# A change to a kernel

A Trainium2 kernel in raw Bass. Each change is traced through the code before it is run; then its result is given, and at the end why.

## The inputs

From the reference program:

~~~python
D_MODEL = 1024
BATCH = 1
SEQ = 256
DEPTH = 2
DEC_BATCH = 8
DEC_SEQ = 4
PAST_LEN = 1024
PAGE_SIZE = 128
N_HEADS = 8
N_KV = 2
HEAD_DIM = 64
GROUP = N_HEADS // N_KV
CMP_LEN = 32
CMP_STRIDE = 16
SEL_BLOCK = 64
N_SEL = 16
WINDOW = 512
Q_BLOCK = 128
ROPE_THETA = 10000.0
SSM_HEADS = 8
SSM_HEAD_DIM = 64
SSM_INNER = SSM_HEADS * SSM_HEAD_DIM
SSM_GROUPS = 2
SSM_STATE = 64
SSM_CONV = 4
SSM_CONV_DIM = SSM_INNER + 2 * SSM_GROUPS * SSM_STATE
SSM_CHUNK = 128
SC_DIM = 512
SC_WIDTH = 3
N_BRANCH = 3
BRANCH_DIM = 512
D_FF = 2816
N_EXPERTS = 8
TOP_K = 2
D_FF_EXPERT = 3584
N_DENSE = (DEPTH + 1) // 2
N_MOE = DEPTH // 2
EPS = 1e-6
NEG_INF = -1e30
FORCED_SCORE = 1e4
Q_DIM = N_HEADS * HEAD_DIM
KV_DIM = N_KV * HEAD_DIM
SPLITS = (Q_DIM, 6 * KV_DIM, 3 * N_HEADS, SSM_INNER, SSM_CONV_DIM, SSM_HEADS, SC_DIM, SC_DIM, SC_DIM, N_BRANCH * D_MODEL)
IN_DIM = sum(SPLITS)
kernel_name = 'nsa_ssd_shortconv_gated_hybrid_step'
~~~

The reference program's inputs, by name, type and shape:

~~~text
x_prompt: float32 [1, 256, 1024]
x_sample: float32 [8, 4, 1024]
cache_nsa_pages: float32 [2, 80, 128, 4, 2, 64]
cache_nsa_window: float32 [2, 8, 512, 2, 2, 64]
state_ssm: float32 [2, 8, 8, 64, 64]
state_ssm_conv: float32 [2, 8, 3, 768]
state_shortconv: float32 [2, 8, 2, 512]
page_table: int32 [8, 8]
norm_mix: float32 [2, 1024]
w_in: float32 [2, 1024, 7200]
q_norm: float32 [2, 64]
k_norm: float32 [2, 3, 64]
w_cmp: float32 [2, 2, 32, 64, 64]
ssm_conv_w: float32 [2, 4, 768]
ssm_conv_b: float32 [2, 768]
ssm_dt_bias: float32 [2, 8]
ssm_a_log: float32 [2, 8]
ssm_d: float32 [2, 8]
ssm_norm: float32 [2, 512]
sc_conv_w: float32 [2, 3, 512]
w_branch: float32 [2, 3, 512, 1024]
w_out: float32 [2, 1024, 1024]
norm_ffn: float32 [2, 1024]
ffn_w_gate: float32 [1, 1024, 2816]
ffn_w_up: float32 [1, 1024, 2816]
ffn_w_down: float32 [1, 2816, 1024]
moe_router: float32 [1, 1024, 8]
moe_w_gate: float32 [1, 8, 1024, 3584]
moe_w_up: float32 [1, 8, 1024, 3584]
moe_w_down: float32 [1, 8, 3584, 1024]
~~~

## The kernel

This version passes the check below. Parts that the changes do not touch are left out, as marked.

~~~python
import math
from contextlib import ExitStack
import numpy as np
import concourse.bass as bass
from concourse import mybir
D, DEPTH = 1024, 2
TP, NB, TD = 256, 8, 4
TS = NB * TD
T = TP + TS
PAST, PAGE, WIN = 1024, 128, 512
NPG = PAST // PAGE
NH, NKV, HD, GRP = 8, 2, 64, 4
# ... lines 13 to 17 left out
P = 128
KD = D // P
HALF = NB // 2
# ... lines 21 to 38 left out
GROUPS = [range(u, u + 2) for u in range(0, 2 * KD, 2)] + [range(u, u + 4) for u in range(2 * KD, 3 * KD, 4)]
# ... lines 40 to 68 left out
def constants():
# ... lines 70 to 72 left out
    c["eps"] = np.full((P, 1), EPS, np.float32)
    c["zero"] = np.zeros((P, 1), np.float32)
    sp = np.zeros((P, 4, P), np.float32)
# ... lines 76 to 78 left out
    c["ones"] = np.ones((P, P), np.float32)
    c["ident"] = eye
    c["head_ones"] = (i[:, None] // HD == np.arange(QT)[None, :] // (QT // 2)).astype(np.float32)
    row_b, row_g, row_r, row_t = i // 32, i // 16 % 2, i // 4 % 4, i % 4
    grp = row_b * 8 + row_g * 4 + row_t
    c["group_sum"] = (grp[:, None] == grp[None, :]).astype(np.float32)
    half = HD // 2
    inv = np.exp(np.float32(-math.log(10000.0)) * np.arange(half, dtype=np.float32) / np.float32(half)).astype(np.float32)
    pos = np.concatenate([np.arange(TP), PAST + np.tile(np.arange(TD), NB)]).astype(np.float32)
    ang = (pos[None, :] * inv[i % half][:, None]).astype(np.float32)
    c["cos"], c["sin"] = np.cos(ang).astype(np.float32), np.where(i[:, None] % HD < half, -np.sin(ang), np.sin(ang)).astype(np.float32)
    c["causal0"] = np.where(i[None, :] <= i[:, None], 0, NEG).astype(np.float32)
    c["causal1"] = np.where(np.arange(TP)[None, :] <= i[:, None] + P, 0, NEG).astype(np.float32)
# ... lines 92 to 94 left out
    c["cmp_mask"] = np.where(vis, 0, NEG).astype(np.float32).reshape(P, -1)
    c["cmp_any"] = vis.any(-1).astype(np.float32)
    tb, tt = np.arange(TS) // TD, np.arange(TS) % TD
    new = [np.where((tb[None, :] == (row_b + HALF * h)[:, None]) & (tt[None, :] <= row_t[:, None]), 0, NEG) for h in range(2)]
    c["new_mask"] = np.concatenate(new, 1).astype(np.float32)
    c["win_mask"] = np.where(np.arange(TD)[None, :] > row_t[:, None], 0, NEG).astype(np.float32)
    c["blk_idx"] = np.broadcast_to(np.arange(1, NMID + 1, dtype=np.float32), (P, NMID))
    c["upto0"] = (i[:, None] <= i[None, :]).astype(np.float32)
    c["decay_mask0"] = ((1 - c["upto0"]) * NEG).astype(np.float32)
    same = tb[:, None] == tb[None, :]
    up = np.zeros((P, TS), np.float32)
    up[:TS] = same & (tt[:, None] <= tt[None, :])
    c["upto2"] = up
    c["decay_mask2"] = ((1 - up) * NEG).astype(np.float32)
    sb = np.zeros((P, TS), np.float32)
    sb[:TS] = same
    c["same2"] = sb
    bc = np.zeros((P, NB), np.float32)
    bc[:TS] = tb[:, None] == np.arange(NB)[None, :]
    c["in_batch"] = bc
    c["iota"] = np.broadcast_to(np.arange(4 * CAP, dtype=np.float32), (P, 4 * CAP))
    c["tok_id"] = (i[:, None] + P * np.arange(3)[None, :]).astype(np.float32)
# ... lines 117 to 128 stand in the diff
for _k, _v in CONST.items():
    CONST_AT[_k] = (_n, _v.shape[1])
    _n += _v.shape[1]
N_CONST = _n
FIRST_CONST = CONST_AT["ones"][0] + CONST_AT["ones"][1]
# ... lines 134 to 142 left out
def build(nc, xT_in, consts, params, wstream, page_table, cmp_pages, slc_pages, win_kT, win_v, win_rows,
          ssm_in, conv_in, sc_in, y_out, kv_out, win_out, ssm_p_out, ssm_s_out, conv_out, sc_out, tok_rows, y_rows):
    f32, i32 = mybir.dt.float32, mybir.dt.int32
    ALU, ACT, AX = mybir.AluOpType, mybir.ActivationFunctionType, mybir.AxisListType
    V, A = nc.vector, nc.scalar
    with ExitStack() as ctx:
# ... lines 149 to 153 left out
        xn_ = sb("xn", KD * T)
        tmp_ = sb("tmp", KD * T)
        oN_ = sb("o_nsa", 4 * T)
        oS_ = sb("o_ssm", 4 * T)
# ... lines 158 to 171 left out
        def view(t, off, *dims):
            n = int(np.prod(dims))
            ap = t[:, off:off + n]
            if len(dims) == 2:
                ap = ap.rearrange("p (a b) -> p a b", b=dims[1])
            elif len(dims) == 3:
                ap = ap.rearrange("p (a b c) -> p a b c", b=dims[1], c=dims[2])
            elif len(dims) == 4:
                ap = ap.rearrange("p (a b c d) -> p a b c d", b=dims[1], c=dims[2], d=dims[3])
            return ap
        xT, xn, tmp = (view(t, 0, KD, T) for t in (xT_, xn_, tmp_))
        oN, oS, oC = (view(t, 0, 4, T) for t in (oN_, oS_, oC_))
        class Region:
            def __init__(self, at):
                self.at = at
            def __call__(self, *dims):
                ap = view(reg, self.at, *dims)
                self.at += int(np.prod(dims))
                assert self.at <= REG, self.at
                return ap
        ra = Region(0)
        qkv = ra(NQKV, T)
# ... lines 194 to 201 stand in the diff
        kx = pages[:, 3 * 4096:].rearrange("p (n k j g c) -> p n k j g c", n=2, k=2, j=JP, g=NKV)
        mx, ssum, rsum, coef = ra(2, GRP), ra(2, GRP), ra(GRP), ra(GRP)
        scratch = ra.at
        rq = view(reg, scratch, 7, T)
        qk_std = view(reg, scratch + 7 * T, 7 * TQ)
# ... lines 207 to 213 left out
        S_s = rs_(PAST + TS)
# ... lines 215 to 227 left out
        xbcp = view(tmp_, 0, 6, XBCW)
        conv_keep = view(std, 0, 6, 3 + NB * 3)
        sc_keep = view(std, 6 * (3 + NB * 3), 4, 2 + NB * 2)
# ... lines 231 to 235 left out
        xbcc = rb(6, T)
# ... lines 237 to 242 left out
        cp = rd(GRP * P)
# ... lines 244 to 250 left out
        hs = rd(NB, GRP, HD)
# ... lines 252 to 254 left out
        early_gates = view(reg, hs_at, 4, T)
# ... lines 256 to 262 left out
        xrow = view(xn_, 0, D)
        res = [view(xn_, D, D), view(oS_, 0, D), view(oC_, 0, D)]
        early, late = view(reg, 0, 3, D), view(reg, 3 * D, 3, D)
# ... lines 266 to 271 left out
        hq = [view(tmp_, r * FCH, FCH) for r in range(4)] + [view(oN_, 0, FCH), view(oN_, FCH, P)]
# ... lines 273 to 277 left out
        def C(name, rows=P):
            a, n = CONST_AT[name]
            return cst[0:rows, a:a + n]
# ... lines 281 to 284 left out
        def bc(ap, axis, n):
            a = ap.unsqueeze(axis)
            shape = list(a.shape)
            shape[axis] = n
            return a.to_broadcast(shape)
        psum = [ctx.enter_context(nc.psum_tensor(f"bank{i}", [P, 512], f32)) for i in range(8)]
        bank_full = [sem(f"bank_full{i}") for i in range(8)]
        bank_free = [sem(f"bank_free{i}") for i in range(8)]
        w_full = [sem(f"w_full{i}") for i in range(RING)]
        w_free = [sem(f"w_free{i}") for i in range(RING)]
# ... lines 295 to 303 stand in the diff
        S = {n: sem(n) for n in names}
        use_of = {}
        moe_base = [0]
        MOE_USES = 24
        assert MOE_USES % 8 == 0
        def filled(key, it=None):
            u = use_of[key]
            n = u // 8 + 1
            return bank_full[u % 8], n if it is None else it * (MOE_USES // 8) + n
# ... lines 313 to 316 left out
        def bank_of(key):
            return psum[use_of[key] % 8]
        def free(key):
            return bank_free[use_of[key] % 8]
# ... lines 321 to 344 left out
        def page_fill(eng, f, back_key):
# ... lines 346 to 348 left out
            first = (hf * HALF + 2 * int(what[3])) * NPG
# ... lines 350 to 360 left out
        def _(pe):
# ... lines 362 to 364 left out
            def bank(key):
                u = uses[0]
                uses[0] += 1
                use_of[key] = u
                if u >= 8:
                    pe.wait_ge(bank_free[u % 8], u // 8)
                return psum[u % 8], bank_full[u % 8]
# ... lines 372 to 383 left out
            def product(key, n, rhs, width=T, w=wblock):
                ps, done = bank(key)
                for k in range(n):
                    wb, release = w()
                    mm = nc.tensor.matmul(ps[:, 0:width], wb, rhs(k), start=(k == 0), stop=(k == n - 1))
                    if release is not None:
                        mm.then_inc(release, 1)
                mm.then_inc(done, 1)
# ... lines 392 to 399 left out
            def spread(key, x):
                ps, done = bank(key)
                for r in range(4):
                    mm = nc.tensor.matmul(ps[:, TQ * r:TQ * r + TQ], C("spread")[:, P * r:P * r + P], x, start=True, stop=True)
                mm.then_inc(done, 1)
            def rms_sum(l, which):
# ... lines 406 to 408 left out
                strip_sums(("ss", l, which), KD, C("ones")[:, 0:QT], square)
                pe.wait_ge(S["inv_ready"], 3 * l + 2 * which + 1)
                spread(("ssb", l, which), std_q)
            def normed_tile(k):
                pe.wait_ge(S["xn_ready"], KD + k + 1)
                return xn[:, k, :]
            ident = C("ident")
            pe.wait_ge(S["const_in"], 16)
            for l in range(DEPTH):
                rms_sum(l, 0)
                def xn_tile(k):
                    pe.wait_ge(S["xn_ready"], KD * 2 * l + k + 1)
                    return xn[:, k, :]
                product(("in", l, 0), KD, xn_tile)
                ps, done = bank(("smallP", l))
                for k in range(KD):
                    mm = nc.tensor.matmul(ps[QT * (k % 4):QT * (k % 4) + QT, 0:T], PR(l, "w_small", 32 * k, 32), xn[:, k, :],
                                          start=(k < 4), stop=(k >= 4))
                mm.then_inc(done, 1)
                product(("in", l, 1), KD, lambda k: xn[:, k, :])
                if l == 0:
                    pe.wait_ge(S["tables_in"], 16)
                pe.wait_ge(S["sT_ready"], l + 1)
                ps, done = bank(("small", l))
                for tt, (t0, n) in enumerate(TILES):
                    mm = nc.tensor.matmul(ps[0:n, 32 * tt:32 * tt + 32], tmp[:, 7, t0:t0 + n], C("stack"), start=True, stop=True)
# ... lines 435 to 450 stand in the diff
                for i in range(7):
                    pe.wait_ge(S["qksq_ready"], 7 * l + i + 1)
                    for r in range(4):
                        mm = nc.tensor.matmul(ps[QT * r:QT * r + QT, TQ * i:TQ * i + TQ], C("head_ones"),
                                              tmp[:, i, TQ * r:TQ * r + TQ], start=True, stop=True)
                mm.then_inc(done, 1)
                product(("in", l, 9), KD, lambda k: xn[:, k, :])
                def rest(i):
                    product(("rest", l, i), KD, lambda k: xn[:, k, :])
                rest(0)
                pe.wait_ge(S["qkv_ready"], l + 1)
                for tt, (t0, n) in enumerate(TILES):
                    ps, done = bank(("vt", l, tt))
                    for br in range(3):
                        mm = nc.tensor.transpose(ps[0:n, br * P:(br + 1) * P], qkv[:, 7 + br, t0:t0 + n], ident)
                    mm.then_inc(done, 1)
                pe.wait_ge(S["qkinv_ready"], l + 1)
                for r in range(4):
                    ps, done = bank(("qkb", l, r))
                    nc.tensor.matmul(ps[:, 0:7 * TQ], C("spread")[:, P * r:P * r + P], qk_std, start=True, stop=True).then_inc(done, 1)
                def compress(hf):
# ... lines 472 to 477 left out
                    for kind in range(2):
# ... lines 479 to 481 left out
                        for a in range(2):
                            for jp in range(JP):
# ... lines 484 to 487 left out
                                if a == 0 and jp == 0:
                                    for (ps, done), n in zip(out, blocks_of):
                                        zero = C("zero").to_broadcast([P, CPG * n + 1])
# ... lines 491 to 512 left out
                nc.tensor.transpose(ps[0:NCP, 0:P], vcTp[:, 0:NCP], ident).then_inc(done, 1)
# ... lines 514 to 562 left out
                pe.wait_ge(S["qbd_ready"], l + 1)
                for hf in range(2):
# ... lines 565 to 577 left out
                    pe.wait_ge(S["pc_ready"], it + 1)
                    ps, done = bank(("imp", l, hf))
                    nc.tensor.matmul(ps[:, 0:NCS], C("group_sum"), S_c[:, 0:NCS], start=True, stop=True).then_inc(done, 1)
                    ps, done = bank(("Tc", l, hf))
                    nc.tensor.transpose(ps[0:NCS, 0:P], S_c[:, 0:NCS], ident).then_inc(done, 1)
                    pe.wait_ge(S["ptc_ready"], it + 1)
# ... lines 584 to 589 left out
                    for o, br, ncol in ((1, 2, WIN), (2, 1, PAST)):
# ... lines 591 to 615 left out
                        pe.wait_ge(S["ss_exp"], 2 * it + o)
# ... lines 617 to 622 left out
                        nc.tensor.transpose(ps[0:TS, 0:P], S_s[:, ncol:ncol + TS], ident).then_inc(done, 1)
                        rest(12 + 5 * hf + 2 * o)
                        pe.wait_ge(S["pts_ready"], 2 * it + o)
# ... lines 626 to 635 left out
                    pe.wait_ge(S["orow_ready"], it + 1)
# ... lines 637 to 641 left out
                def merge_gates(q):
                    for u in GROUPS[q]:
                        product(("gate", l, u), KD, lambda k: xn[:, k, :])
# ... lines 645 to 649 left out
                pe.wait_ge(S["attn_done"], l + 1)
# ... lines 651 to 654 left out
                for c in range(NCHUNK):
# ... lines 656 to 666 left out
                        nc.tensor.matmul(ps[:, 0:w], C("ones", n), decay[0:n, part * 512:part * 512 + w],
                                         start=True, stop=True).then_inc(done, 1)
# ... lines 669 to 674 left out
                    nc.tensor.transpose(ps[0:n, 0:P], xbcc[:, 4, t0:t0 + n], ident).then_inc(done, 1)
                    for g in range(NKV):
                        ps, done = bank(("CB", cc, g))
                        gd = slice(HD * g, HD * g + HD)
                        nc.tensor.matmul(ps[0:n, 0:n], xbcc[gd, 4, t0:t0 + n], xbcc[gd, 5, t0:t0 + n],
                                         start=True, stop=True).then_inc(done, 1)
                    merge_group((3, 5, 7)[c])
                    pe.wait_ge(S["dec_ready"], cc + 1)
                    pe.wait_ge(S["xdt_ready"], cc + 1)
                    if c > 0:
                        pe.wait_ge(S["cp_ready"], 2 * l + c)
# ... lines 686 to 691 left out
                    for j in range(2):
                        for g in range(NKV):
                            for h2 in range(2):
                                hh = g * GRP + 2 * j + h2
# ... lines 696 to 710 left out
                    pe.wait_ge(S["btok_ready"], cc + 1)
                    if c < 2:
# ... lines 713 to 719 left out
                        merge_group((4, 6)[c])
                        if c == 0:
                            pe.wait_ge(S["h_ready"], 2 * l + 1)
# ... lines 723 to 728 stand in the diff
                                    mm = nc.tensor.matmul(ps[HD * g:HD * g + HD, 256 * i:256 * i + 256],
# ... lines 730 to 736 stand in the diff
                pe.wait_ge(S["inv_ready"], 3 * l + 2)
                spread(("yb", l), std_q)
                product(("gate", l, GROUPS[9][1]), KD, lambda k: xn[:, k, :])
                pe.wait_ge(S["oS_ready"], l + 1)
                for u in GROUPS[8]:
                    product(("proj", l, u), 4, lambda k: oS[:, k, :])
                for u in GROUPS[9][2:]:
                    product(("gate", l, u), KD, lambda k: xn[:, k, :])
                for u in GROUPS[9]:
                    product(("proj", l, u), 4, lambda k: oS[:, k, :])
                pe.wait_ge(S["merged_ready"], l + 1)
                for m in range(KD):
                    product(("o", l, m), KD, lambda k: merged[:, k, :])
                rms_sum(l, 1)
                if l == 0:
                    for f in range(NFD):
                        product(("fg", f), KD, normed_tile if f == 0 else lambda k: xn[:, k, :])
                        product(("fu", f), KD, lambda k: xn[:, k, :])
                    pe.wait_ge(*released(("fu", NFD - 1)))
                    for m in range(KD):
                        product(("fd", m), NFD, lambda k: h[:, k, :])
            ps, done = bank(("routerP",))
            for k in range(KD):
                pe.wait_ge(S["xn_ready"], KD * (2 * DEPTH - 1) + k + 1)
                mm = nc.tensor.matmul(ps[QT * (k % 4):QT * (k % 4) + QT, 0:T], PR(k // 4, "router", QT * (k % 4), QT), xn[:, k, :],
# ... lines 762 to 765 left out
            for tt, (t0, n) in enumerate(TILES):
                mm = nc.tensor.matmul(ps[0:n, NE * tt:NE * tt + NE], rT[:, t0:t0 + n], C("stack")[:, 0:NE], start=True, stop=True)
            mm.then_inc(done, 1)
            for tt, (t0, n) in enumerate(TILES):
                for hf in range(2):
                    ps, done = bank(("xtk", tt, hf))
                    for k in range(4):
                        mm = nc.tensor.transpose(ps[0:n, k * P:(k + 1) * P], xn[:, 4 * hf + k, t0:t0 + n], ident)
# ... lines 774 to 776 left out
            for tt, (t0, n) in enumerate(TILES):
                nc.tensor.matmul(ps[:, 0:NE], C("ones", n), mask[0:n, tt, :], start=(tt == 0), stop=(tt == 2))
# ... lines 779 to 781 left out
                    nc.tensor.matmul(o, C("ones")[:, 0:n], mask[:, t2, :], start=(t2 == 0), stop=False)
                mm = nc.tensor.matmul(o, C("before", n)[:, 0:n], mask[0:n, tt, :], start=(tt == 0), stop=True)
# ... lines 784 to 819 left out
                        mm = nc.tensor.transpose(ps[:, (k - k0) * CAP:(k - k0 + 1) * CAP], xrow[0:CAP, c0:c0 + P], C("ident", CAP)[:, 0:CAP])
# ... lines 821 to 967 left out
        def _(pool):
            pool.dma_start(ptab[0:1, :], page_table).then_inc(S["ptab_in"], 16)
            pool.wait_ge(S["ptab_in"], 16)
            def fill(f):
# ... lines 972 to 981 left out
                pool.dma_start(view(pages, at, HALF, WIN),
                             win_kT[l, :, hf * HALF:(hf + 1) * HALF, :]).then_inc(fill_at[f][1], 16)
                for bi in range(HALF):
                    pool.dma_start(view(pages, at + 2048 + bi * 512, 4, P),
# ... lines 986 to 997 left out
            for l in range(DEPTH):
# ... lines 999 to 1012 left out
                pool.dma_start(hs, ssm_in[l]).then_inc(S["hs_in"], 16)
                if l == 0:
                    for f in FILLS[10:13]:
# ... lines 1016 to 1022 stand in the diff
            pool.wait_ge(S["win_done"], 32)
            nc.gpsimd.memset(turn[:, :], 0.0).then_inc(S["turn_ready"], 1)
            pool.wait_ge(S["turn_ready"], 1)
# ... lines 1026 to 1047 left out
        def _(act):
# ... lines 1049 to 1053 left out
            def copy(out, in_):
                return A.activation(out, in_, ACT.Copy)
            def evac(key, out, cols, rows=P, name=None):
# ... lines 1057 to 1061 left out
                copy(out, src).then_inc(free(key), 1)
            def evac_cmp(key, out, prompt=None):
                act.wait_ge(*filled(key))
                ps = bank_of(key)
                last = copy(out, ps[:, 1:2 * (NCS + 1) + 1].rearrange("p (b c) -> p b c", b=2)[:, :, 0:NCS])
# ... lines 1067 to 1069 left out
            def signal(name):
                marks[0] += 1
                k = marks[0] % MARKS
                A.activation(mark[0:1, k:k + 1], eps[0:1, :], ACT.Copy).then_inc(S[name], 1)
            eps = C("eps")
# ... lines 1075 to 1092 left out
            for l in range(DEPTH):
# ... lines 1094 to 1106 left out
                copy(tmp[:, 7, :], bank_of(("smallP", l))[:, 0:T]).then_inc(free(("smallP", l)), 1)
                signal("sT_ready")
# ... lines 1109 to 1111 left out
                copy(small[0:TS, 2, :], ps[0:TS, 64:96]).then_inc(S["small_ready"], 1)
                copy(small[:, 0:2, :], ps[:, 0:64].rearrange("p (a b) -> p a b", a=2)).then_inc(free(("small", l)), 1)
                act.wait_ge(*released(("small", l)))
                A.activation(gates[0:TS, 2, :], small[0:TS, 2, 0:24], ACT.Sigmoid)
# ... lines 1116 to 1125 stand in the diff
                ps = bank_of(("gB", l))
                copy(gB.rearrange("p a b c -> p (a b c)"), ps[:, 0:384]).then_inc(free(("gB", l)), 1)
                qkv_tile(8)
                act.wait_ge(*filled(("qkss", l)))
# ... lines 1130 to 1133 left out
                signal("qkv_ready")
                def rest(i):
# ... lines 1136 to 1141 left out
                    if kind == "x":
                        copy(xbcp[:, j, 3:3 + TP], ps[:, 0:TP])
                        copy(xbcp[:, j, 3 + TP:].rearrange("p (b k) -> p b k", b=NB)[:, :, 3:],
                             ps[:, TP:T].rearrange("p (b k) -> p b k", b=NB)).then_inc(free(key), 1)
                    elif kind == "z":
                        A.activation(oS[:, j, :], ps[:, 0:T], ACT.Silu).then_inc(free(key), 1)
                    elif kind == "c":
                        if j >= 2:
                            act.wait_ge(*released(("rest", l, REST.index(("h", j - 2)))))
                        copy(scc[:, j % 2, :], ps[:, 0:T]).then_inc(free(key), 1)
                    else:
                        copy(oC[:, j, :], ps[:, 0:T]).then_inc(free(key), 1)
# ... lines 1154 to 1156 left out
                signal("vtok_ready")
                for p2 in range(2):
                    for g in range(NKV):
                        for n in range(2):
                            last = copy(kx[HD * p2:HD * p2 + HD, n, 1, :, g, :],
# ... lines 1162 to 1165 left out
                for kind, (o, op) in enumerate(((kvT[0][0], kcTp), (kvT[0][1], vcTp))):
                    for k in range(2):
                        evac_cmp(("cmp", l, 0, kind, k), o[:, 2 * k:2 * k + 2, :], op[:, 0:NCP] if k else None)
                    signal("vcT_ready")
                evac(("vcp", l), vcp[0:NCP, :], P, NCP)
                signal("vc_ready")
                def pair_exp(m):
                    w, nkc = pair_width(m)
                    for g in range(NKV):
                        s = S_p[g][:, 0:GRP * w * nkc].rearrange("p (r k) -> p r k", r=GRP)
                        act.wait_ge(S["smax"], 12 * l + 2 * m + g + 1)
                        for r in range(GRP):
# ... lines 1178 to 1181 left out
                for m in range(6):
                    w, nkc = pair_width(m)
                    if m == CMP1_PAIR:
                        for kind, k in ((0, 0), (0, 1), (1, 0), (1, 1)):
                            evac_cmp(("cmp", l, 1, kind, k), kvT[1][kind][:, 2 * k:2 * k + 2, :])
                        signal("vcT_ready")
# ... lines 1188 to 1191 left out
                    signal("pt_ready")
# ... lines 1193 to 1196 left out
                for hf in range(2):
                    it = 2 * l + hf
                    if hf == 1:
                        act.wait_ge(S["orow_ready"], it)
                    evac(("vct", l, hf), vc[0:NCS, :, :], 512, NCS)
                    signal("vc_ready")
                    act.wait_ge(S["scmax"], it + 1)
                    A.activation(S_c[:, 0:NCS], S_c[:, 0:NCS], ACT.Exp, bias=smx[:, 0:1], accum_out=ssm[:, 0:1]).then_inc(S["sc_exp"], 1)
                    rest(12 + 5 * hf)
                    evac(("Tc", l, hf), PT_c[0:NCS, :], P, NCS)
                    signal("ptc_ready")
                    for o, br, ncol in ((1, 2, WIN), (2, 1, PAST)):
                        act.wait_ge(S["ssmax"], 2 * it + o)
                        A.activation(S_s[:, 0:ncol + TS], S_s[:, 0:ncol + TS], ACT.Exp, bias=smx[:, br:br + 1],
                                     accum_out=ssm[:, br:br + 1]).then_inc(S["ss_exp"], 1)
# ... lines 1212 to 1214 left out
                        evac(("Tn", l, hf, br), PT_s[0:TS, 8, :], P, TS)
                        signal("pts_ready")
                        rest(12 + 5 * hf + 2 * o)
                act.wait_ge(S["attn_done"], l + 1)
                act.wait_ge(S["kv_done"], 16 * (l + 1))
                A.activation(ea, PR(l, "a_log", 0, NH), ACT.Exp).then_inc(S["ea_ready"], 1)
                act.wait_ge(S["spa"], l + 1)
                A.activation(sp_e, sp_e, ACT.Exp, scale=-1.0).then_inc(S["sp_exp"], 1)
                def sigmoid(q):
                    for u in GROUPS[q]:
                        key = ("gate", l, u)
                        act.wait_ge(*filled(key))
                        v = u - 4
                        if 4 <= v < KD:
                            act.wait_ge(*released(("proj", l, v)))
                        elif v >= KD:
                            act.wait_ge(S["part_sum"], 2 * KD * l + v - KD + 1)
                        A.activation(gate_buffer(u), bank_of(key)[:, 0:T], ACT.Sigmoid).then_inc(free(key), 1)
                sigmoid(0)
                sigmoid(1)
                act.wait_ge(S["xbcc_raw"], l + 1)
                A.activation(xbcc, xbcc, ACT.Silu).then_inc(S["xbcc_ready"], 1)
                sigmoid(2)
                for c in range(NCHUNK):
# ... lines 1239 to 1241 left out
                    if c > 0:
                        sigmoid(2 * c + 2)
                    act.wait_ge(S["tl_sub"], cc + 1)
                    A.activation(tail[0:n, :], tail[0:n, :], ACT.Exp).then_inc(S["tl_ready"], 1)
                    act.wait_ge(S["seg_ready"], cc + 1)
                    A.activation(eB[:, 0:w], eB[:, 0:w], ACT.Exp).then_inc(S["eb_ready"], 1)
                    A.activation(decay[0:n, 0:w], decay[0:n, 0:w], ACT.Exp).then_inc(S["dec_exp"], 1)
                    evac(("btok", cc), btok[0:n, :], P, n)
                    signal("btok_ready")
                    sigmoid(2 * c + 3)
                act.wait_ge(S["y_ready"], l + 1)
                A.activation(tmp[:, 0:4, :], oS, ACT.Square).then_inc(S["ysq_ready"], 1)
                act.wait_ge(*filled(("yss", l)))
                act.wait_ge(S["cc_done"], 32 * (l + 1))
                ps = bank_of(("yss", l))
                A.activation(std_q, ps[:, 0:TQ], ACT.Sqrt, bias=eps, scale=1.0 / SSMI).then_inc(free(("yss", l)), 1)
                sigmoid(8)
                sigmoid(9)
                act.wait_ge(S["hs_done"], 16 * (l + 1))
                act.wait_ge(S["hp_done"], 16 * (l + 1))
                rms(l, 1)
                if l == 0:
                    for f in range(NFD):
# ... lines 1265 to 1274 left out
            signal("xtok_ready")
# ... lines 1276 to 1280 left out
            def take(key, out, rows, cols, it):
# ... lines 1282 to 1286 left out
                copy(out, src).then_inc(free(key), 1)
# ... lines 1288 to 1298 left out
            with act.Fori(0, n_it) as it:
                for i in [it * UNROLL + n for n in range(UNROLL)]:
# ... lines 1301 to 1329 left out
                    copy(yS[0:CAP, 0:512], ps[0:CAP, 0:512])
                    copy(yS[0:QT, 512:D], ps[CAP:P, 0:512]).then_inc(free(("dn", 0)), 1)
# ... lines 1332 to 1335 left out
        def _(dve):
# ... lines 1337 to 1341 left out
            def signal(name):
                marks[0] += 1
                k = MARKS + marks[0] % MARKS
                V.memset(mark[0:1, k:k + 1], 0.0).then_inc(S[name], 1)
# ... lines 1346 to 1350 left out
            V.memset(gates, 0.0)
            V.memset(small, 0.0).then_inc(S["zeroed"], 1)
            dve.wait_ge(S["par_in"], 16)
            def rms(l, which, w):
# ... lines 1355 to 1358 left out
                for k in range(KD):
                    V.scalar_tensor_tensor(xn[:, k, :], xT[:, k, :], PR(l, w, k), ps[:, 0:T], ALU.mult, ALU.mult)\
                        .then_inc(S["xn_ready"], 1)
                dve.wait_ge(S["xn_ready"], KD * (2 * l + which + 1))
                give_back(("ssb", l, which))
            for l in range(DEPTH):
# ... lines 1365 to 1370 stand in the diff
                        V.tensor_tensor(rq[:, i, :], rq[:, i, :], C("sin"), ALU.mult)
                        V.tensor_tensor(qkv[:, i, :], qkv[:, i, :], C("cos"), ALU.mult).then_inc(S["rot_cos"], 1)
                        dve.wait_ge(S["rot_cos"], 7 * l + i + 1)
                        last = V.tensor_tensor(qkv[:, i, :], qkv[:, i, :], rq[:, i, :], ALU.add)
# ... lines 1375 to 1383 left out
                signal("qk_ready")
# ... lines 1385 to 1391 left out
                def pair_softmax(m):
# ... lines 1393 to 1395 left out
                    if br == 0:
                        mask = C("cmp_mask")[:, qt * NCP:(qt + 1) * NCP]
                    else:
                        mask = C(("causal0", "causal1")[qt])
                    parts = nkc
                    nr = GRP // parts
                    for g in range(NKV):
                        s = S_p[g][:, 0:GRP * w].rearrange("p (r k) -> p r k", r=GRP)
                        if m:
                            dve.wait_ge(*filled(("T", l, m - 1, g, pair_width(m - 1)[1] - 1)))
                        for part in range(parts):
                            dve.wait_ge(*filled(("S", l, m, g, part)))
                            ps = bank_of(("S", l, m, g, part))
                            V.scalar_tensor_tensor(s[:, part * nr:(part + 1) * nr, :],
                                                   ps[:, 0:nr * w].rearrange("p (r k) -> p r k", r=nr), HD ** -0.5,
                                                   bc(mask, 1, nr), ALU.mult, ALU.add).then_inc(free(("S", l, m, g, part)), 1)
                        dve.wait_ge(*released(("S", l, m, g, parts - 1)))
                        V.tensor_reduce(mx[:, g, :], s, AX.X, ALU.max, negate=True).then_inc(S["smax"], 1)
                def pair_norm(m):
# ... lines 1415 to 1417 left out
                    dve.wait_ge(S["gates_ready"], l + 1)
                    for g in range(NKV):
# ... lines 1420 to 1422 left out
                        gate = gates[:, qt, g * 12:(g + 1) * 12].rearrange("p (r k) -> p r k", k=3)[:, :, br]
# ... lines 1424 to 1426 left out
                        V.tensor_tensor(s, s, bc(coef, 2, w), ALU.mult).then_inc(S["norm_ready"], 1)
# ... lines 1428 to 1474 left out
                last.then_inc(S["qbd_ready"], 1)
                for hf in range(2):
# ... lines 1477 to 1481 left out
                    V.tensor_reduce(smx[:, 0:1], S_c[:, 0:NCS], AX.X, ALU.max, negate=True).then_inc(S["scmax"], 1)
                    rest(12 + 5 * hf)
                    dve.wait_ge(S["sc_exp"], it + 1)
                    link(V.reciprocal(srs[:, 0:1], ssm[:, 0:1]))
                    V.tensor_scalar(S_c[:, 0:NCS], S_c[:, 0:NCS], srs[:, 0:1], None, ALU.mult).then_inc(S["pc_ready"], 1)
# ... lines 1487 to 1499 left out
                    for o, br, ncol in ((1, 2, WIN), (2, 1, PAST)):
# ... lines 1501 to 1516 left out
                        V.tensor_reduce(smx[:, br:br + 1], S_s[:, 0:ncol + TS], AX.X, ALU.max, negate=True).then_inc(S["ssmax"], 1)
                        rest(12 + 5 * hf + 2 * o - 1)
                        rest(12 + 5 * hf + 2 * o)
                        dve.wait_ge(S["ss_exp"], 2 * it + o)
# ... lines 1521 to 1549 left out
                V.tensor_tensor(sp_v, small[:, :, 24:32], bc(PR(l, "dt_bias", 0, NH), 1, 3), ALU.add).then_inc(S["attn_done"], 1)
                dve.wait_ge(S["attn_done"], l + 1)
# ... lines 1552 to 1590 left out
                def merge(q):
                    for u in GROUPS[q]:
                        m = MERGE[u][1]
                        gate = gate_buffer(u)
                        dve.wait_ge(*released(("gate", l, u)))
# ... lines 1596 to 1598 left out
                        V.tensor_tensor(dst, ps[:, 0:T], gate, ALU.mult).then_inc(free(("proj", l, u)), 1)
                        if u >= KD:
# ... lines 1601 to 1605 left out
                            V.tensor_tensor(merged[:, m, :], merged[:, m, :], gate, ALU.add).then_inc(S["part_sum"], 1)
# ... lines 1607 to 1613 left out
                def decay_start(c):
                    n = TILES[c][1]
                    up = C("upto0") if c < 2 else C("upto2", TS)
                    V.tensor_tensor(decay[0:n, 0:NH * n].rearrange("p (h t) -> p h t", h=NH), bc(up, 1, NH),
                                    bc(dta[0:n, c, :], 2, n), ALU.mult).then_inc(S["dD_ready"], 1)
                decay_start(0)
                merge(2)
                for c in range(NCHUNK):
# ... lines 1622 to 1633 left out
                    V.tensor_tensor(tail[0:n, :], acs[0:n, NH:], acs[0:n, 0:NH], ALU.subtract).then_inc(S["tl_sub"], 1)
# ... lines 1635 to 1641 left out
                    V.tensor_tensor(d3, d3, bc(mk, 1, NH), ALU.add).then_inc(S["seg_ready"], 1)
                    dve.wait_ge(*filled(("xtok", cc)))
                    ps = bank_of(("xtok", cc))
                    V.tensor_tensor(xdt[0:n, :].rearrange("p (h d) -> p h d", h=NH), ps[0:n, 0:512].rearrange("p (h d) -> p h d", h=NH),
                                    bc(dt[0:n, c, :], 2, HD), ALU.mult).then_inc(free(("xtok", cc)), 1)
                    dve.wait_ge(*released(("xtok", cc)))
                    dve.wait_ge(S["tl_ready"], cc + 1)
                    V.tensor_tensor(xtl[0:n, :].rearrange("p (h d) -> p h d", h=NH), xdt[0:n, :].rearrange("p (h d) -> p h d", h=NH),
                                    bc(tail[0:n, :], 2, HD), ALU.mult).then_inc(S["xdt_ready"], 1)
                    dve.wait_ge(S["dec_exp"], cc + 1)
                    for g in range(NKV):
                        dve.wait_ge(*filled(("CB", cc, g)))
                        ps = bank_of(("CB", cc, g))
                        V.tensor_tensor(d3[:, 4 * g:4 * g + 4, :], d3[:, 4 * g:4 * g + 4, :],
                                        bc(ps[0:n, 0:n], 1, GRP), ALU.mult).then_inc(free(("CB", cc, g)), 1)
                    dve.wait_ge(*released(("CB", cc, 1)))
                    signal("dec_ready")
                    dve.wait_ge(S["eb_ready"], cc + 1)
                    if c > 0:
                        for g in range(NKV):
                            gd = slice(HD * g, HD * g + HD)
                            last = V.tensor_tensor(cp[gd, 0:GRP * n].rearrange("p (h t) -> p h t", h=GRP),
                                                   bc(xbcc[gd, 5, t0:t0 + n], 1, GRP),
                                                   eB[gd, g * GRP * n:(g + 1) * GRP * n].rearrange("p (h t) -> p h t", h=GRP), ALU.mult)
                        last.then_inc(S["cp_ready"], 1)
                    if c == 2:
                        dve.wait_ge(S["btok_ready"], cc + 1)
                        V.tensor_tensor(bm[0:HD, :, :], bc(btok[0:HD, :], 1, NB), bc(C("in_batch", HD), 2, P), ALU.mult)\
                            .then_inc(S["bm_ready"], 1)
# ... lines 1671 to 1674 left out
                    for g in range(NKV):
                        dve.wait_ge(*filled(("y", cc, g)))
                        ps = bank_of(("y", cc, g))
                        for j in range(2):
                            last = V.scalar_tensor_tensor(xbcc[:, 2 * g + j, t0:t0 + n], xbcc[:, 2 * g + j, t0:t0 + n],
# ... lines 1680 to 1682 left out
                    if c < 2:
                        dve.wait_ge(*filled(("hd", cc)))
                        ps = bank_of(("hd", cc))
                        for g in range(NKV):
                            gd = slice(HD * g, HD * g + HD)
                            new = ps[gd, 0:256].rearrange("p (h d) -> p h d", h=GRP)
                            if c == 0:
                                last = V.tensor_copy(hT[gd, :, :], new)
                            else:
                                e3 = eB[gd, 0:w].rearrange("p (h t) -> p h t", h=NH)[:, 4 * g:4 * g + 4, n - 1]
                                link(V.tensor_tensor(hT[gd, :, :], hT[gd, :, :], bc(e3, 2, HD), ALU.mult))
                                last = V.tensor_tensor(hT[gd, :, :], hT[gd, :, :], new, ALU.add)
                        last.then_inc(free(("hd", cc)), 1)
# ... lines 1696 to 1701 stand in the diff
                            e4 = eB[gd, 0:w].rearrange("p (h b t) -> p h b t", h=NH, b=NB)[:, 4 * g:4 * g + 4, :, TD - 1]
                            last = V.tensor_tensor(hs[gd, :, :, :], hs[gd, :, :, :],
                                                   bc(e4.rearrange("p h b -> p b h"), 3, HD), ALU.mult)
                        link(last)
                        for b2 in range(NB // 2):
                            dve.wait_ge(*filled(("hsd", l, b2)))
                            ps = bank_of(("hsd", l, b2))
                            hv = hs[:, 2 * b2:2 * b2 + 2, :, :]
# ... lines 1710 to 1716 stand in the diff
                ps = bank_of(("yb", l))
                for j in range(4):
                    last = V.scalar_tensor_tensor(oS[:, j, :], oS[:, j, :], PR(l, "ssm_norm", j), ps[:, 0:T], ALU.mult, ALU.mult)
                last.then_inc(S["oS_ready"], 1)
# ... lines 1721 to 1727 left out
                signal("merged_ready")
# ... lines 1729 to 1751 left out
            signal("rT_ready")
            dve.wait_ge(*filled(("router",)))
            ps = bank_of(("router",))
            V.tensor_copy(rl[0:TS, 2, :], ps[0:TS, 16:24])
            V.tensor_copy(rl[:, 0:2, :], ps[:, 0:16].rearrange("p (a b) -> p a b", a=2)).then_inc(free(("router",)), 1)
            dve.wait_ge(*released(("router",)))
            prefer = bc(C("exp_rank"), 1, 3)
            def best(src, sel, m):
                link(V.tensor_reduce(m, src, AX.X, ALU.max))
                link(V.tensor_tensor(sel, src, m.to_broadcast([P, 3, NE]), ALU.is_equal))
# ... lines 1762 to 1810 left out
            def make_pick(i):
                ex = dve.value_load(passes[0:1, bass.ds(i, 1)], min_val=0, max_val=NE - 1)
                slot = dve.value_load(passes[0:1, bass.ds(i + 16, 1)], min_val=0, max_val=3 * CAP)
                for tt, (t0, n) in enumerate(TILES):
                    mine = rank[0:n, tt, bass.ds(ex, 1)]
# ... lines 1816 to 1891 left out
        br = np.stack([blocks(wb[0][head_tiles(np.arange(512))]), blocks(wb[1]), blocks(wb[2])])
# ... lines 1893 to 1996 left out
    return tuple(np.ascontiguousarray(v) for v in (
        y[:TP].reshape(1, TP, D), y[TP:].reshape(NB, TD, D), nsa_p, nsa_s, win_p, win_s, ssm_p, ssm_s,
        conv_p, conv_s, sc_p, sc_s))
~~~

## The check

Each version is built for the chip and then run in the instruction-level simulator with its race detector on. The run must end, and the outputs must be finite and agree with the reference within bounds. A version can fail by a data race, a semaphore race, a deadlock, NaN or inf, wrong values, a read of memory that it has not written, or a refusal by the build. The simulator fills memory that was never written with NaN and refuses most reads of bytes that still belong to an earlier tile.

## Change 1, to the kernel above

~~~diff
--- before.py
+++ after.py
@@ -117,12 +117,6 @@
     c["stack"] = (i[:, None] % QT == np.arange(QT)[None, :]).astype(np.float32)
     c["before"] = (i[:, None] < i[None, :]).astype(np.float32)
     c["exp_rank"] = np.broadcast_to(NE - np.arange(NE, dtype=np.float32), (P, NE))
-    sel = np.zeros((P, 12, P), np.float32)
-    for br in range(3):
-        for r in range(GRP):
-            for g in range(NKV):
-                sel[(g * GRP + r) * 3 + br, br * GRP + r, g * HD:(g + 1) * HD] = 1
-    c["gate_sel"] = sel.reshape(P, -1)
     return c
 CONST = constants()
 CONST_AT, _n = {}, 0
@@ -194,8 +188,8 @@
         vtok = ra(3, 3, P)
         gates = ra(3, 24)
         small = ra(3, 32)
-        gT = ra(TS)
         gB = ra(3, GRP, TS)
+        gX = view(oS_, 0, NKV, 3 * GRP * TS)
         kvT = [(ra(HALF, NCS), ra(HALF, NCS)), (view(oC_, 0, HALF, NCS), view(oC_, HALF * NCS, HALF, NCS))]
         kcTp, vcTp = ra(NCP + 1), ra(NCP + 1)
         vcp = ra(P)
@@ -295,9 +289,9 @@
         pg_full = [sem(f"pg_full{i}") for i in range(6)]
         names = ("const_in par_in tables_in x_in0 x_in1 ptab_in sq_ready xn_ready x_ready small_ready gates_ready qkv_ready qksq_ready "
                  "inv_ready qkinv_ready rot_in0 rot_in1 rot_cos qk_ready vtok_ready vcT_ready vc_ready smax exp_ready norm_ready pt_ready "
-                 "qbd_ready scmax sc_exp pc_ready ptc_ready ssmax ss_exp pts_ready orow_ready gT_ready attn_done "
+                 "qbd_ready scmax sc_exp pc_ready ptc_ready ssmax ss_exp pts_ready orow_ready gX_ready attn_done "
                  "st_in xbcc_raw xbcc_ready cols_ready spa sp_exp ea_ready dD_ready eb_ready seg_ready dec_exp "
-                 "dec_ready tl_sub tl_ready cp_ready xdt_ready btok_ready h_ready bm_ready y_ready ysq_ready "
+                 "dec_ready tl_sub tl_ready cp_ready xdt_ready btok_ready h_ready hs_new bm_ready y_ready ysq_ready "
                  "oS_ready part_sum merged_ready cnt_ready pick_ready table_ready zero_ready "
                  "re_sub re_exp kv_done hp_done hs_done cc_done win_done dve_chain act_chain zeroed y_done "
                  "oC_ready hs_in kxk_ready kxv_ready xtok_ready rows_out idx_ready xrow_in turn_ready rows_ready y_rows_out early_in0 early_in1 early_in2 late_in0 late_in1 late_in2 tile_ready sT_ready rT_ready").split()
@@ -435,16 +429,12 @@
                 mm.then_inc(done, 1)
                 for i in range(2, 5):
                     product(("in", l, i), KD, lambda k: xn[:, k, :])
-                pe.wait_ge(S["gates_ready"], l + 1)
-                ps, done = bank(("gT", l))
-                nc.tensor.transpose(ps[0:24, 0:TS], gates[0:TS, 2, :], C("ident", TS)[:, 0:TS]).then_inc(done, 1)
                 for i in range(5, 8):
                     product(("in", l, i), KD, lambda k: xn[:, k, :])
-                pe.wait_ge(S["gT_ready"], l + 1)
+                pe.wait_ge(S["gX_ready"], l + 1)
                 ps, done = bank(("gB", l))
-                for j in range(12):
-                    mm = nc.tensor.matmul(ps[:, j * TS:(j + 1) * TS], C("gate_sel", 24)[:, j * P:(j + 1) * P],
-                                          gT[0:24, :], start=True, stop=True)
+                for g in range(NKV):
+                    mm = nc.tensor.matmul(ps[HD * g:HD * g + HD, 0:3 * GRP * TS], C("ones", TS)[:, 0:HD], gX[0:TS, g, :], start=True, stop=True)
                 mm.then_inc(done, 1)
                 product(("in", l, 8), KD, lambda k: xn[:, k, :])
                 ps, done = bank(("qkss", l))
@@ -723,6 +713,8 @@
                     else:
                         pe.wait_ge(S["bm_ready"], l + 1)
                         for b2 in range(NB // 2):
+                            if b2 % 2 == 0:
+                                product(("gate", l, GROUPS[8][b2 // 2]), KD, lambda k: xn[:, k, :])
                             ps, done = bank(("hsd", l, b2))
                             for i in range(2):
                                 for g in range(NKV):
@@ -730,7 +722,8 @@
                                                           bm[0:HD, 2 * b2 + i, g * HD:(g + 1) * HD],
                                                           xtl[0:HD, g * 256:(g + 1) * 256], start=True, stop=True)
                             mm.then_inc(done, 1)
-                merge_gates(8)
+                for u in GROUPS[8][2:]:
+                    product(("gate", l, u), KD, lambda k: xn[:, k, :])
                 pe.wait_ge(S["ysq_ready"], l + 1)
                 strip_sums(("yss", l), 4, C("ones")[:, 0:QT], lambda k: tmp[:, k, :])
                 product(("gate", l, GROUPS[9][0]), KD, lambda k: xn[:, k, :])
@@ -1016,7 +1009,7 @@
                         fill(f)
                 pool.wait_ge(S["h_ready"], 2 * l + 2)
                 pool.dma_start(ssm_p_out[l], hT).then_inc(S["hp_done"], 16)
-                pool.wait_ge(S["y_ready"], l + 1)
+                pool.wait_ge(S["hs_new"], l + 1)
                 pool.dma_start(ssm_s_out[l], hs).then_inc(S["hs_done"], 16)
                 pool.wait_ge(S["hp_done"], 16 * (l + 1))
                 pool.wait_ge(S["hs_done"], 16 * (l + 1))
@@ -1116,10 +1109,6 @@
                 A.activation(gates[:, 0:2, :], small[:, 0:2, 0:24], ACT.Sigmoid).then_inc(S["gates_ready"], 1)
                 for i in range(2, 5):
                     qkv_tile(i)
-                act.wait_ge(*filled(("gT", l)))
-                ps = bank_of(("gT", l))
-                copy(gT[0:24, :], ps[0:24, 0:TS]).then_inc(free(("gT", l)), 1)
-                signal("gT_ready")
                 for i in range(5, 8):
                     qkv_tile(i)
                 act.wait_ge(*filled(("gB", l)))
@@ -1365,6 +1354,12 @@
                 rms(l, 0, "norm_mix")
                 if l == 0:
                     dve.wait_ge(S["tables_in"], 16)
+                dve.wait_ge(S["gates_ready"], l + 1)
+                for g in range(NKV):
+                    mine = gates[0:TS, 2, 12 * g:12 * g + 12].rearrange("p (r k) -> p k r", k=3)
+                    one = bc(bc(C("ident", TS)[:, 0:TS], 1, GRP), 1, 3)
+                    last = V.tensor_tensor(gX[0:TS, g, :].rearrange("p (k r t) -> p k r t", k=3, r=GRP), bc(mine, 3, TS), one, ALU.mult)
+                last.then_inc(S["gX_ready"], 1)
                 for part, (i0, i1) in enumerate(ROT_PARTS):
                     dve.wait_ge(S[("rot_in0", "rot_in1")[part]], 64 * (l + 1))
                     for i in range(i0, i1):
@@ -1696,6 +1691,7 @@
                         dve.wait_ge(*released(("hd", cc)))
                         signal("h_ready")
                     else:
+                        V.tensor_tensor(oS, oS, xbcc[:, 0:4, :], ALU.mult).then_inc(S["y_ready"], 1)
                         dve.wait_ge(*filled(("hsd", l, 0)))
                         for g in range(NKV):
                             gd = slice(HD * g, HD * g + HD)
@@ -1710,7 +1706,7 @@
                             V.tensor_tensor(hv, hv, ps[:, 0:512].rearrange("p (b h d) -> p b h d", b=2, h=GRP), ALU.add)\
                                 .then_inc(free(("hsd", l, b2)), 1)
                         dve.wait_ge(*released(("hsd", l, 3)))
-                V.tensor_tensor(oS, oS, xbcc[:, 0:4, :], ALU.mult).then_inc(S["y_ready"], 1)
+                        signal("hs_new")
                 dve.wait_ge(*released(("yss", l)))
                 V.reciprocal(std_q, std_q).then_inc(S["inv_ready"], 1)
                 dve.wait_ge(*filled(("yb", l)))
~~~

### Trace

1. Hunks in order.
 - Constants: `gate_sel` is dropped, so `N_CONST` shrinks.
 - Buffers: `gT` goes; `gX` appears as a view of `oS_`, shape [P, 2, 384].
 - Names: `gT_ready` becomes `gX_ready`; `hs_new` is added.
 - PE gates: the `("gT", l)` transpose and its bank use go; `gB` becomes two matmuls into partitions 0-63 and 64-127.
 - PE state: two products of `GROUPS[8]` move in among the `hsd` blocks, and `GROUPS[8][2:]` stays after them.
 - Pool: the `ssm_s_out` DMA waits on `hs_new` instead of `y_ready`.
 - ACT: the `gT` evacuation goes.
 - DVE: it builds `gX` before the rotation; the `oS *= xbcc` product with `y_ready` moves ahead of the `hs` update; `signal("hs_new")` follows that update.

2. Does `gX` fit, and is its content right? T is 256 + 32 = 288, so `oS_` has 1152 columns and `gX` takes 768. `mine` is [32, 3, 4], broadcast to [32, 3, 4, 32]; `one` is `ident` broadcast to the same shape. So `gX[t', g, k, r, t]` is gate[t', 12g + 3r + k] where t' = t, else 0. The ones matmul over 32 partitions gives gate[t, 12g + 3r + k] on every row of half g. The deleted selector put `(g * GRP + r) * 3 + br` at block `br * GRP + r`, and that is the same mapping. The output is 384 fp32 columns, inside one bank.

3. Are these operands legal? Both DVE inputs start at partition 0, so no quadrant mismatch arises. Three free dimensions already occur in the `hs[gd, :, :, :]` product by `e4`. The two `gB` matmuls each use `start=True` in one bank. The Trainium skill's PSUM page says that the clear covers the bank times the written quadrants; quadrants 0-1 and 2-3 are disjoint, so neither clears the other's bits. Every written column is overwritten.

4. Are the bytes of `gX` free? DVE writes them after `dve.wait_ge(S["gates_ready"], l + 1)`. The next writers shown are ACT's `z` tiles, `A.activation(oS[:, j, :], ...)` in `rest`. ACT reaches these only after waiting on `filled(("gB", l))`, which fires when PE has read `gX`. For l = 1 the old `oS` was read by layer 0's `proj` matmuls, whose results DVE merged before its own `merged_ready`. Ordered in the printed code.

5. Can the new DVE wait close a cycle? `gates_ready` needs `small`, which needs `sT_ready` from ACT and `xn_ready` from DVE's `rms`, which precedes the new wait. No printed step on that path needs the rotation. PE's tiles 2 to 7 are freed by ACT's `qkv_tile`. The only removed wait pairs are `gT` filled and `gT_ready`, and both ends are gone. This opens no cycle.

6. Does the moved `y_ready` product have its inputs? Its operands are `oS` and `xbcc[:, 0:4, :]`; the `xbcc` updates come in the `y` loop just above. Lines 1680 to 1682 are left out, so the chaining there is not visible. In the old code with c = 2 the `hsd` work stood between the two. The last part of this question rests on unseen lines and stays open as a minor risk. `hs_new` follows the wait on `released(("hsd", l, 3))`, so the pool DMA reads a finished `hs`.

7. Does the interleaving of `gate` products keep the bank ring alive? First the groups: `GROUPS` has eight pairs from `range(0, 16, 2)`, then range(16, 20) and range(20, 24). So `GROUPS[8]` is 16, 17, 18, 19. The loop inserts a product at b2 = 0 (index 0, gate 16) and at b2 = 2 (index 1, gate 17). Each `product` and each `hsd` block calls `bank` once.

8. Let gate 16 take use u. PE's order after `bm_ready` is then:
 - u: gate 16
 - u+1: hsd 0
 - u+2: hsd 1
 - u+3: gate 17
 - u+4: hsd 2
 - u+5: hsd 3
 - u+6: gate 18
 - u+7: gate 19
 - then the `ysq_ready` wait, and `strip_sums(("yss", l), ...)` at u+8.

 The body of `strip_sums` is left out, but `filled(("yss", l))` and `bank_of(("yss", l))` look up `use_of`, which among the printed lines only `bank` sets, one use per key. So `yss` falls on the bank of gate 16, whatever u mod 8 is.

9. What must happen before `yss` gets it? `bank` runs `pe.wait_ge(bank_free[u % 8], u // 8)`, with u+8 in place of u. That asks for every earlier use of the bank to be freed, gate 16 included. Gate 16 is freed only by `A.activation(gate_buffer(u), bank_of(key)[:, 0:T], ACT.Sigmoid).then_inc(free(key), 1)` inside `sigmoid(8)`.

10. Where does ACT run `sigmoid(8)`? Groups 0, 1 and 2 come before the chunk loop. In the loop c = 0 gives 3, c = 1 gives 4 and 5, and c = 2 gives 6 and 7. After the loop ACT waits on `y_ready`, squares into `tmp`, then executes `act.wait_ge(*filled(("yss", l)))`, then the `Sqrt`, and only then `sigmoid(8)`. ACT's queue is strict FIFO, so `sigmoid(8)` cannot pass that wait.

11. The cycle: PE's `yss` matmuls wait for gate 16's bank; gate 16's bank waits for ACT's `sigmoid(8)`; `sigmoid(8)` stands behind `filled(("yss", l))`; that fires only from PE's `yss` matmuls. Could another free meet the count? Each use frees its bank once, and the value u // 8 of that bank for `yss` includes gate 16's increment. DVE offers none: it stops at `dve.wait_ge(*released(("yss", l)))`.

12. Comparison with the order before the change: hsd 0 was at u, hsd 1 to 3 at u+1 to u+3, gates 16 to 19 at u+4 to u+7, and `yss` at u+8 on hsd 0's bank. DVE frees that by its `hv` addition without needing ACT's `yss` step. The ring therefore turned, with exactly eight uses of distance. Moving gate 16 in front of hsd 0 puts the one holder that needs `yss` exactly eight uses back.

13. Weighing. The new gate broadcast appears sound in layout, banks and order, and the `hs_new` split is ordered. The bank cycle is independent of timing and arises in layer 0, at the first `yss`. It depends on no data value. Any race possible in the unseen lines of step 6 would be only possible, while this stop is certain. The forecast is that PE, ACT and DVE come to rest around `yss` in layer 0, and the run does not end.

Verdict before the run: it deadlocks (chance of passing: 3 in 100).

### Result

The version deadlocked.

~~~text
DeadlockException: Deadlock detected!
simulate(): machine quiescent with 46 timeline(s) still parked — deadlock:
  core 0 I-11967: parked on SemWait { wait: SyncWait { sync_type: semaphore, id: 115, ant_name: Some("bank_free7"), wait_mode: sem_ge_imm, wait_value: Some(35), wait_reg: None }, receive_overhead_ns: 8 }
  core 0 I-12993: parked on SemWait { wait: SyncWait { sync_type: semaphore, id: 104, ant_name: Some("bank_full4"), wait_mode: sem_ge_imm, wait_value: Some(25), wait_reg: None }, receive_overhead_ns: 4 }
  core 0 I-14648: parked on SemWait { wait: SyncWait { sync_type: semaphore, id: 112, ant_name: Some("bank_free4"), wait_mode: sem_ge_imm, wait_value: Some(25), wait_reg: None }, receive_overhead_ns: 7 }
  core 0 I-16428: parked on SemWait { wait: SyncWait { sync_type: semaphore, id: 123, ant_name: Some("w_free1"), wait_mode: sem_ge_reg, wait_value: None, wait_reg: Some("SP_tmp_8879") }, receive_overhead_ns: 0 }
  core 0 I-1729: parked on SemWait { wait: SyncWait { sync_type: semaphore, id: 112, ant_name: Some("bank_free4"), wait_mode: sem_ge_imm, wait_value: Some(24), wait_reg: None }, receive_overhead_ns: 29 }
[cut]
~~~

## Trying a fix

Step 11 found this cycle. At yss, use 196, PE needs bank_free4 at 24; ACT needs bank_full4 at 25 and DVE bank_free4 at 25. The bank_free7 and w_free1 waits are others, and the message is cut. Gate 16 must come within seven uses of yss, behind hsd 0.

~~~diff
--- before.py
+++ after.py
@@ -714,5 +714,5 @@
                         pe.wait_ge(S["bm_ready"], l + 1)
                         for b2 in range(NB // 2):
-                            if b2 % 2 == 0:
+                            if b2 % 2 == 1:
                                 product(("gate", l, GROUPS[8][b2 // 2]), KD, lambda k: xn[:, k, :])
                             ps, done = bank(("hsd", l, b2))
~~~

The order becomes hsd 0, gate 16, hsd 1, hsd 2, gate 17, hsd 3, gates 18 and 19, yss. Then yss follows hsd 0 by eight uses, and DVE frees that bank without yss. Gate 20 now reuses gate 16's bank, which sigmoid(8) frees after yss is filled. Use counts and weight order stay the same. The main remaining risk is a race hidden so far by the stop, around the earlier y_ready product and unseen buffer overlaps. Chance of passing: 80 in 100.

The patched version passed the check.

The run confirms that the reordered blocks let the ring turn; the patched version was not run on a chip. The patch cures the cycle, adds no wait and keeps both products among the `hsd` blocks, but gives up gate 16's place ahead of `hsd` 0. "Gate 16 must come within seven uses of yss" is too strong: freeing it on ACT before the wait on `yss` would also break this cycle, provided that the `part_sum` wait in `sigmoid` is met by then, which rests on left-out lines. The other hunks passed only together.

## Why change 1 failed

The rule comes from the printed `bank`: a use may start only when the use eight places back has been freed, so that free must not depend on the later use. Before the change `hsd` 0 held that place, and DVE frees it without `yss`. A chip would hang too: the Trainium skill's page on hangs names unsatisfiable semaphore waits as a cause.

The trace in hindsight. The forecast was right, and by the right cause. Steps 8 to 11 decided it.

Step 5 has one false line: "The only removed wait pairs are `gT` filled and `gT_ready`". The diff also removes PE's `pe.wait_ge(S["gates_ready"], l + 1)` and Pool's wait on `y_ready`. The increments of both semaphores remain; `gates_ready` now also holds DVE before it builds `gX`.

Step 8 inferred one use for `strip_sums`, whose body is left out; the bank 4 values agree. Step 12 calls gate 16 "the one holder that needs `yss`". Gates 17 to 19 are also freed only in `sigmoid(8)`, but they stand fewer than eight uses before `yss`.

Step 6 left the chaining before the moved `y_ready` product open. The patched version keeps that product and passed in the simulator, which settles the doubt there but not on a chip.

To carry over. When matmul blocks are reordered in a rotating ring of eight PSUM banks, find for each block the one eight uses back, and check that the free does not depend on the later block, whether by the freeing engine's own wait or through another engine.
